# A change to a kernel

A Trainium2 kernel in Tile. Each change is traced through the code before it is run; then its result is given, and at the end why.

## The inputs

From the reference program:

~~~python
D_MODEL = 1024
BATCH = 1
SEQ = 1024
DEPTH = 2
N_META = 16
EPS = 1e-6
SSD_D_INNER = 2 * D_MODEL
SSD_HEAD_DIM = 64
SSD_HEADS = SSD_D_INNER // SSD_HEAD_DIM
SSD_GROUPS = 8
SSD_HPG = SSD_HEADS // SSD_GROUPS
SSD_STATE = 128
SSD_CONV = 4
SSD_CHUNK = 128
SSD_CONV_DIM = SSD_D_INNER + 2 * SSD_GROUPS * SSD_STATE
SSD_IN_DIM = SSD_D_INNER + SSD_CONV_DIM + SSD_HEADS
MLA_HEADS = 16
MLA_NOPE = 64
MLA_ROPE = 32
MLA_V = 64
MLA_QK = MLA_NOPE + MLA_ROPE
MLA_Q_RANK = 384
MLA_KV_RANK = 256
MLA_IN_DIM = MLA_Q_RANK + MLA_KV_RANK + MLA_ROPE
ROPE_THETA = 10000.0
ATTN_BLOCK = 128
D_FF = 4 * D_MODEL
N_SSD_LAYERS = (DEPTH + 1) // 2
N_MLA_LAYERS = DEPTH // 2
kernel_name = "hybrid_ssd_mla_meta_trunk"
_drawn_inputs = setup_inputs
def setup_inputs(seed: int = 0) -> dict:
    key = jax.random.key(seed)
    ks = jax.random.split(key, 24)
    f32 = jnp.float32
    def nrm(k, shape, fan_in):
        return jax.random.normal(k, shape, f32) * (fan_in ** -0.5)
    def gain(k, shape):
        return 1.0 + 0.02 * jax.random.normal(k, shape, f32)
    ns, nm = N_SSD_LAYERS, N_MLA_LAYERS
    dt0 = jnp.exp(jax.random.uniform(ks[7], (ns, SSD_HEADS), f32, np.log(1e-3), np.log(1e-1)))
    return {
        "x": jax.random.normal(ks[0], (BATCH, SEQ, D_MODEL), f32),
        "meta_tokens": jax.random.normal(ks[1], (N_META, D_MODEL), f32),
        "ln_mix": gain(ks[2], (DEPTH, D_MODEL)),
        "ln_mlp": gain(ks[3], (DEPTH, D_MODEL)),
        "ssd_w_in": nrm(ks[4], (ns, D_MODEL, SSD_IN_DIM), D_MODEL),
        "ssd_conv_w": nrm(ks[5], (ns, SSD_CONV, SSD_CONV_DIM), SSD_CONV),
        "ssd_conv_b": 0.02 * jax.random.normal(ks[6], (ns, SSD_CONV_DIM), f32),
        "ssd_dt_bias": dt0 + jnp.log(-jnp.expm1(-dt0)),
        "ssd_a_log": jnp.log(jax.random.uniform(ks[8], (ns, SSD_HEADS), f32, 1.0, 16.0)),
        "ssd_d": 1.0 + 0.1 * jax.random.normal(ks[9], (ns, SSD_HEADS), f32),
        "ssd_norm": gain(ks[10], (ns, SSD_D_INNER)),
        "ssd_w_out": nrm(ks[11], (ns, SSD_D_INNER, D_MODEL), SSD_D_INNER),
        "mla_w_in": nrm(ks[12], (nm, D_MODEL, MLA_IN_DIM), D_MODEL),
        "mla_q_a_norm": gain(ks[13], (nm, MLA_Q_RANK)),
        "mla_w_q_b": nrm(ks[14], (nm, MLA_Q_RANK, MLA_HEADS * MLA_QK), MLA_Q_RANK),
        "mla_kv_a_norm": gain(ks[15], (nm, MLA_KV_RANK)),
        "mla_w_kv_b": nrm(ks[16], (nm, MLA_KV_RANK, MLA_HEADS * (MLA_NOPE + MLA_V)), MLA_KV_RANK),
        "mla_q_norm": gain(ks[17], (nm, MLA_QK)),
        "mla_k_norm": gain(ks[18], (nm, MLA_QK)),
        "mla_w_out": nrm(ks[19], (nm, MLA_HEADS * MLA_V, D_MODEL), MLA_HEADS * MLA_V),
        "mlp_w_up": nrm(ks[20], (DEPTH, D_MODEL, D_FF), D_MODEL),
        "mlp_w_down": nrm(ks[21], (DEPTH, D_FF, D_MODEL), D_FF),
    }
def setup_inputs(seed=0):
    import zlib
    import numpy as np
    out = dict(_drawn_inputs(seed))
    spreads = {}
    factors = {'ln_mlp': 2.932,
     'ssd_norm': 3.664,
     'mla_q_a_norm': 8.0,
     'mla_kv_a_norm': 8.0,
     'mla_q_norm': 8.0,
     'mla_k_norm': 8.0}
    for name, (base, spread) in spreads.items():
        noise = np.random.default_rng([zlib.crc32(name.encode()), seed]).standard_normal(out[name].shape)
        drawn = base * np.exp(spread * noise) if base else spread * noise
        out[name] = __import__('jax').numpy.asarray(drawn.astype(out[name].dtype))
    for name, factor in factors.items():
        out[name] = (out[name] * factor).astype(out[name].dtype)
    return out
~~~

## The kernel

This version passes the check below. Parts that the changes do not touch are left out, as marked.

~~~python
import numpy as np
from contextlib import ExitStack
import concourse.bass as bass
import concourse.tile as tile
from concourse import mybir
from concourse.masks import make_identity
from concourse._compat import with_exitstack
F32 = mybir.dt.float32
F32R = mybir.dt.float32r
BF16 = mybir.dt.bfloat16
AF = mybir.ActivationFunctionType
ALU = mybir.AluOpType
AX = mybir.AxisListType
PSUM = bass.MemoryType.PSUM
DRAM = bass.MemoryType.DRAM
P = 128
D = 1024
KD = D // P
SEQ = 1024
META = 16
T = SEQ + META
# ... lines 22 to 27 stand in the diff
HPG = 4
HEADS = 32
CONVD = 4096
DFF = 4096
AH = 16
NOPE, ROPE, VD, QK = 64, 32, 64, 96
QR, KVR = 384, 256
NEG = -1.0e30
@with_exitstack
def trunk(ctx: ExitStack, tc, x, meta, ln_mix, ln_mlp, w_in, conv_w, conv_b, dt_bias, a_log, d_skip,
          ssd_norm, w_out, m_in, q_a_g, w_qb, kv_a_g, w_kvb, q_g, k_g, m_out, w_up, w_down,
          rope, out, dbg=None):
    nc = tc.nc
    V, S, G, PE = nc.vector, nc.scalar, nc.gpsimd, nc.tensor
    const = ctx.enter_context(tc.tile_pool(reuse_waits="tile", name="const", bufs=1))
    dram = ctx.enter_context(tc.tile_pool(reuse_waits="tile", name="dram", bufs=1, space=DRAM))
    right = ExitStack()
    actp = right.enter_context(tc.tile_pool(reuse_waits="tile", name="acts", bufs=1, side="right"))
    hn = actp.tile([P, KD, 2, T], F32R, name="hn")
    def x_rows(i):
        return meta if i == 0 else x[0, (i - 1) * P:i * P, :]
    xin_stack = ExitStack()
    xin = xin_stack.enter_context(tc.tile_pool(reuse_waits="tile", name="xin", bufs=4, side="right"))
    def x_load(i):
        xt = xin.tile([P, D], F32, name="xt")
        nc.sync.dma_start(xt[:CHUNKS[i][1], :], x_rows(i))
        return xt
    x_tiles = [x_load(i) for i in range(2)]
    g0 = xin.tile([P, D], F32, name="g0", bufs=1)
    nc.sync.dma_start(g0, ln_mix[0].partition_broadcast(P))
    x_tiles += [x_load(i) for i in range(2, 4)]
    ident = const.tile([P, P], F32, name="ident")
    make_identity(nc, ident)
    ones = const.tile([P, P], F32, name="ones")
    V.memset(ones, 1.0)
    tri = const.tile([P, P], F32, name="tri")
    G.affine_select(out=tri, in_=ones, compare_op=ALU.is_ge, fill=0.0, base=0,
                    pattern=[[1, P]], channel_multiplier=-1)
    mhalf = const.tile([P, 32], F32, name="mhalf")
    V.memset(mhalf, -0.5)
# ... lines 68 to 70 left out
    with tc.tile_pool(reuse_waits="tile", name="prows", bufs=1) as pr, \
            tc.tile_pool(reuse_waits="tile", name="prps", bufs=1, space=PSUM) as prps:
        rows = pr.tile([P, P], F32, name="rows")
        V.memset(rows, 0.0)
        for r0, src in ((R_MIX, ln_mix.rearrange("d (k p) -> (d k) p", p=P)),
# ... lines 76 to 80 left out
            nc.sync.dma_start(rows[r0:r0 + src.shape[0], :], src)
# ... lines 82 to 84 left out
        PE.transpose(tpp[:, 0, :], rows, ident)
        PE.transpose(tpp[:, 1, :], crow, ident)
        V.tensor_copy(prm, tpp[:, 0, :])
        V.tensor_scalar(cw, tpp[:, 1, :], 0.5, None, ALU.mult)
        V.tensor_scalar(prm[:, R_CB:R_CB + 32], prm[:, R_CB:R_CB + 32], 0.5, None, ALU.mult)
    def split_into(hi, lo, src, eng_hi, eng_lo):
        if eng_hi is S:
            S.copy(hi, src)
        else:
            eng_hi.tensor_copy(hi, src)
        eng_lo.tensor_tensor(lo, src, hi.bitcast(F32), ALU.subtract)
    def mm3(ps, pairs):
        n = len(pairs)
        for i, (whi, wlo, xhi, xlo) in enumerate(pairs):
            PE.matmul(ps, whi, xhi, start=i == 0, stop=False)
            PE.matmul(ps, whi, xlo, start=False, stop=False)
# ... lines 101 to 107 stand in the diff
        kt, m = src.shape[0] // P, src.shape[1]
        n = kt * m
        raw = wraw_pool.tile([P, WE], F32, name="wraw")
        nc.sync.dma_start(raw[:, :n].rearrange("p (k m) -> p k m", k=kt), src.rearrange("(k p) m -> p k m", p=P))
        hl = whl_pool.tile([P, 2, WE], F32R, name="whl")
        split_into(hl[:, 0, :n], hl[:, 1, :n], raw[:, :n], S, G)
        return [hl[:, i, :n].rearrange("p (k m) -> p k m", k=kt) for i in range(2)]
    def gain_split(h, row0, acts, sq_sum, pool, pieces):
        for k in range(KD):
            gn = prm[:, row0 + k:row0 + k + 1]
            for t0, n in pieces:
                ts = slice(t0, t0 + n)
                S.activation(acts[k][:, 0, ts], h[:, k, ts], AF.Copy, scale=gn)
                V.scalar_tensor_tensor(acts[k][:, 1, ts], h[:, k, ts], gn, acts[k][:, 0, ts].bitcast(F32),
                                       ALU.mult, ALU.subtract)
            for i, (t0, n) in enumerate(pieces):
                ts = slice(t0, t0 + n)
                if k == 0:
                    S.activation(sq_sum[:, ts], h[:, k, ts], AF.Square)
                else:
                    sq = pool.tile([P, 512], F32, name="sqk")[:, :n]
                    S.activation(sq, h[:, k, ts], AF.Square)
                    (V if k == KD - 1 or i == 0 else G).tensor_tensor(sq_sum[:, ts], sq_sum[:, ts], sq, ALU.add)
# ... lines 131 to 136 left out
    ssd = ExitStack()
    psm = ssd.enter_context(tc.tile_pool(reuse_waits="tile", name="psm", bufs=3, space=PSUM))
    psa = ssd.enter_context(tc.tile_pool(reuse_waits="tile", name="psa", bufs=2, space=PSUM))
    sp = ssd.enter_context(tc.tile_pool(reuse_waits="tile", name="sp", bufs=1))
    spb = ssd.enter_context(tc.tile_pool(reuse_waits="tile", name="spb", bufs=2))
    def proj_part(w, m, t0, n, evac):
        ps = psm.tile([P, 512], F32, name="psm")
# ... lines 144 to 148 left out
        for t0, n in THIRDS:
            proj_part(w, m, t0, n, evac)
    def x_chunk(i):
        c0, n = CHUNKS[i]
# ... lines 153 to 155 left out
        junk = xin.tile([P, D], F32, name="junk", bufs=1)
# ... lines 157 to 213 left out
    with tc.tile_pool(reuse_waits="tile", name="dtp", bufs=1) as dp:
# ... lines 215 to 231 left out
        done = 0
        for t0, n in THIRDS:
            if t0 == 0:
                for i in range(3):
                    x_chunk(i)
                done = 3
# ... lines 238 to 246 left out
        S.activation(e, e, AF.Exp, scale=-1.0)
# ... lines 248 to 269 left out
        for src, dst in ((v, dtk), (acs, ack)):
            ps = psa.tile([P, 9, HEADS], F32, name="tp")
# ... lines 272 to 283 left out
    spa = ssd.enter_context(tc.tile_pool(reuse_waits="tile", name="spa", bufs=2))
    def ssd_core(g, xT, bT, cT, zs):
        h0 = HPG * g
        gsq = spa.tile([P, T], F32, name="gsq")
        st = None
        for c, (c0, n) in enumerate(CHUNKS):
# ... lines 290 to 293 left out
            tp = psa.tile([P, 512], F32, name="tp")
# ... lines 295 to 341 left out
            sq = spa.tile([P, 2, P], F32, name="sq")
            S.activation(sq[:, :, :n], yc[:, :, :n], AF.Square)
            G.tensor_tensor(gsq[:, cs], sq[:, 0, :n], sq[:, 1, :n], ALU.add)
            yield
        srow = spa.tile([1, T], F32, name="srow", bufs=1)
        for t0, n in THIRDS:
            ps = psm.tile([P, 512], F32, name="psm")
            PE.matmul(ps[0:1, :n], ones[:, 0:1], gsq[:, t0:t0 + n], start=True, stop=True)
            S.copy(srow[:, t0:t0 + n], ps[0:1, :n])
# ... lines 351 to 353 left out
        V.tensor_scalar(gr, gr, 1.0 / 256.0, 4.0 * EPS, ALU.mult, ALU.add)
        G.tensor_tensor(gr, gr, mhalf[:TR, :TC], ALU.pow)
# ... lines 356 to 358 left out
    for g in range(GROUPS - 1):
        core = ssd_core(g, *cur)
        done = [0, 0]
        def between():
            done[0] += 1
            while done[1] * 6 < done[0] * 10:
                done[1] += 1
                next(core, None)
        cur = (*in_proj_bcx(g + 1, between), in_proj_z(g + 1, spa, between))
    right.close()
    right = ExitStack()
    hres = right.enter_context(tc.tile_pool(reuse_waits="tile", name="hres", bufs=1, side="right"))
    h = hres.tile([P, KD, T], F32, name="h")
    def out_cols(psp, name, acts, wsrc, m0, mn, pieces, first=False):
        whi, wlo = load_w(wsrc)
        for m in range(mn):
            ms = slice(m * P, (m + 1) * P)
            for t0, n in pieces:
                ts = slice(t0, t0 + n)
                ps = psp.tile([P, 512], F32, name=name)
                mm3(ps[:, :n], [(whi[:, k, ms], wlo[:, k, ms], a[:, 0, ts], a[:, 1, ts]) for k, a in enumerate(acts)])
                if first:
# ... lines 381 to 386 stand in the diff
        rb = spa.tile([P, T], F32, name="gsq")
        nc.sync.dma_start(rb, grs_d[g, :].partition_broadcast(P))
        raw = spa.tile([P, 2, T], F32, name="zs") if g % 2 == 0 else spb.tile([P, 2, T], F32, name="xT")
        nc.sync.dma_start(raw, gscr[g * 256:(g + 1) * 256, :].rearrange("(j p) t -> p j t", p=P))
        acts = []
        for j in range(2):
            k = 2 * g + j
            a = oap.tile([P, 2, T], F32R, name="oact")
            for t0, n in THIRDS:
                ts = slice(t0, t0 + n)
                V.scalar_tensor_tensor(raw[:, j, ts], raw[:, j, ts], prm[:, R_SN + k:R_SN + k + 1], rb[:, ts],
                                       ALU.mult, ALU.mult)
                split_into(a[:, 0, ts], a[:, 1, ts], raw[:, j, ts], S, G)
            acts.append(a)
# ... lines 401 to 407 stand in the diff
            xt = spb.tile([P, 3 + T], F32, name="pre")[:, :D]
            nc.sync.dma_start(xt[:n, :], x_rows(i))
            for b in range(2):
                ps = psm.tile([P, 4, P], F32, name="psm")
                for j in range(4):
                    PE.transpose(ps[:, j, :n], xt[:n, (4 * b + j) * P:(4 * b + j + 1) * P], ident[:n, :n])
                hs = h[:, 4 * b:4 * b + 4, c0:c0 + n]
                V.tensor_tensor(hs, hs, ps[:, :, :n], ALU.add)
            yield
    acts0 = ssd_acts(0)
    core = ssd_core(GROUPS - 1, *cur)
    outs = ssd_out(0, acts0, True)
    acts = ssd_acts(1)
    for i, _ in enumerate(core):
        if i in (1, 3):
            next(outs)
        if i == 4:
            outs = ssd_out(1, acts)
        if i in (5, 7):
            next(outs)
    res = residual()
    for g in range(2, GROUPS):
        for _ in ssd_out(g, ssd_acts(g)):
            next(res, None)
    for _ in res:
        pass
    ssd.close()
    oap_stack.close()
    if dbg == "ssd":
        for k in range(KD):
            nc.sync.dma_start(out[0, :, :].rearrange("t (k p) -> p k t", p=P)[:, k, :], h[:, k, META:])
        right.close()
        return
    def mlp(h, layer, pieces, tail=None):
        FC = 256
        with ExitStack() as st:
            ap_ = st.enter_context(tc.tile_pool(reuse_waits="tile", name="mact", bufs=KD))
            xs = [ap_.tile([P, 2, T], F32R, name="mx") for _ in range(KD)]
            one = st.enter_context(tc.tile_pool(reuse_waits="tile", name="mone", bufs=1))
            rb = one.tile([P, T], F32, name="rb")
            tp = st.enter_context(tc.tile_pool(reuse_waits="tile", name="mtmp", bufs=4))
            hp = st.enter_context(tc.tile_pool(reuse_waits="tile", name="mhid", bufs=4))
            pd = st.enter_context(tc.tile_pool(reuse_waits="tile", name="mpd", bufs=4, space=PSUM))
            pu = st.enter_context(tc.tile_pool(reuse_waits="tile", name="mpu", bufs=4, space=PSUM))
# ... lines 452 to 468 left out
            def up(c):
                hid = []
                for m in range(FC // P):
                    whi, wlo = load_w(w_up[layer, :, c * FC + m * P:c * FC + (m + 1) * P])
                    a = hp.tile([P, 2, T], F32R, name="hid")
                    for t0, n in pieces:
# ... lines 475 to 481 left out
                        split_into(a[:, 0, ts], a[:, 1, ts], r, S, G)
                    hid.append(a)
                return hid
            def down(c, hid, order):
                for m0 in (0, 4):
                    whi, wlo = load_w(w_down[layer, c * FC:(c + 1) * FC, m0 * P:(m0 + 4) * P])
                    for m, (t0, n) in order:
                        ms = slice(m * P, (m + 1) * P)
                        ts = slice(t0, t0 + n)
# ... lines 491 to 493 left out
                        V.tensor_tensor(h[:, m0 + m, ts], h[:, m0 + m, ts], ps[:, :n], ALU.add)
# ... lines 495 to 497 left out
            for c in range(nch):
                cur = up(c)
                if prev is not None:
                    down(c - 1, prev, order)
                prev = cur
            if tail is None:
                down(nch - 1, prev, order)
            else:
                tail(lambda p: down(nch - 1, prev, [(m, p) for m in range(KD)]), pieces)
    mlp(h, 0, THIRDS)
    if dbg == "mlp0":
        for k in range(KD):
            nc.sync.dma_start(out[0, :, :].rearrange("t (k p) -> p k t", p=P)[:, k, :], h[:, k, META:])
        right.close()
        return
    oscr = dram.tile([D, T], F32, name="oscr")
    hspill2 = dram.tile([P, KD, T], F32, name="hspill2")
    sums_d = dram.tile([AH, SEQ], F32, name="sums_d")
    rec_d = dram.tile([AH, SEQ], F32, name="rec_d")
    NQ = SEQ // P
# ... lines 518 to 524 stand in the diff
    tabs = lat_stack.enter_context(tc.tile_pool(reuse_waits="tile", name="tabs", bufs=1))
    cos2 = tabs.tile([P, 9, ROPE], F32, name="cos2")
    sin2 = tabs.tile([P, 9, ROPE], F32, name="sin2")
    qg = tabs.tile([P, QK], F32, name="qg")
    kg = tabs.tile([P, QK], F32, name="kg")
    idb = cst.tile([P, P], BF16, name="idb")
    maskb = cst.tile([P, 2 * P], BF16, name="maskb")
    maskq = cst.tile([P, P], F32, name="maskq")
    V.tensor_copy(idb, ident)
    nc.sync.dma_start(qg, q_g.partition_broadcast(P).rearrange("p o d -> p (o d)"))
    nc.sync.dma_start(kg, k_g.partition_broadcast(P).rearrange("p o d -> p (o d)"))
    gcol = cst.tile([QK, 2], F32, name="gcol")
    V.memset(gcol, 1.0)
    nc.sync.dma_start(gcol[:NOPE, 0:1], q_g.rearrange("o d -> d o")[:NOPE, :])
    nc.sync.dma_start(gcol[:NOPE, 1:2], k_g.rearrange("o d -> d o")[:NOPE, :])
# ... lines 540 to 561 stand in the diff
        V.tensor_copy(maskb[:, P:], mk)
        G.affine_select(out=maskq, in_=ng, compare_op=ALU.is_gt, fill=0.0, base=0,
                        pattern=[[1, P]], channel_multiplier=-1)
    with ExitStack() as st:
        sm = st.enter_context(tc.tile_pool(reuse_waits="tile", name="asm", bufs=1))
        sqp = st.enter_context(tc.tile_pool(reuse_waits="tile", name="asq", bufs=3))
        pt = st.enter_context(tc.tile_pool(reuse_waits="tile", name="apt", bufs=1, space=PSUM))
        pp = st.enter_context(tc.tile_pool(reuse_waits="tile", name="aps", bufs=4, space=PSUM))
        hsq = sm.tile([P, T], F32, name="hsq")
        sq = [sm.tile([P, T], F32, name=f"asq{i}") for i in range(2)]
        kpT = sm.tile([ROPE, T], F32, name="kpT")
        ap_ = st.enter_context(tc.tile_pool(reuse_waits="tile", name="aact", bufs=KD))
        xs = [ap_.tile([P, 2, T], F32R, name="ax") for _ in range(KD)]
        gain_split(h, R_MIX + KD, xs, hsq, sqp, THIRDS)
# ... lines 576 to 582 stand in the diff
        for m in range(6):
            mw = P if m < 5 else ROPE
            whi, wlo = load_w(m_in[0, :, m * P:m * P + mw])
            for t0, n in THIRDS:
                ts = slice(t0, t0 + n)
                ps = pp.tile([P, 512], F32, name="aps")
                mm3(ps[:mw, :n], [(whi[:, k, :], wlo[:, k, :], xs[k][:, 0, ts], xs[k][:, 1, ts])
                                  for k in range(KD)])
                if m == 5:
                    V.tensor_copy(kpT[:, ts], ps[:ROPE, :n])
                    continue
                if m in (0, 3):
                    S.activation(sq[m // 3][:, ts], ps[:, :n], AF.Square)
                else:
                    sqt = sqp.tile([P, 512], F32, name="sqk")[:, :n]
                    S.activation(sqt, ps[:, :n], AF.Square)
                    G.tensor_tensor(sq[m // 3][:, ts], sq[m // 3][:, ts], sqt, ALU.add)
                dst = qlat[m] if m < 3 else kvlat[m - 3]
                gn = prm[:, R_QA + m:R_QA + m + 1]
                S.activation(dst[:, 0, ts], ps[:, :n], AF.Copy, scale=gn)
# ... lines 603 to 627 stand in the diff
            k2 = sm.tile([P, 9, ROPE], F32, name=f"k2{w_}")[pr_, cs_, :]
            V.tensor_tensor(kr, pe[pr_, cs_, :], bc(rh, nn, ROPE), ALU.mult)
            V.tensor_tensor(k2, kr, kr, ALU.mult)
            V.tensor_reduce(sp_, k2, AX.X, ALU.add)
            V.tensor_scalar(sp_, sp_, 1.0 / QK, EPS, ALU.mult, ALU.add)
            V.tensor_tensor(ek[pr_, cs_], sp_, msk, ALU.mult)
            V.tensor_tensor(kr, kr, kg[pr_, NOPE:].unsqueeze(1).to_broadcast([nn, w_, ROPE]), ALU.mult)
            V.tensor_tensor(kpe[pr_, cs_, :], kr, cos2[pr_, cs_, :], ALU.mult)
            V.tensor_tensor(k2[:, :, 0:hd], kr[:, :, hd:], sin2[pr_, cs_, 0:hd], ALU.mult)
            V.tensor_tensor(k2[:, :, hd:], kr[:, :, 0:hd], sin2[pr_, cs_, hd:], ALU.mult)
# ... lines 638 to 643 stand in the diff
    qTl = [hb.tile([P, SEQ], F32R, name=f"qTl{i}") for i in range(NB)]
    kTh = [hb.tile([P, T], F32R, name=f"kTh{i}") for i in range(NB)]
    kTl = [hb.tile([P, T], F32R, name=f"kTl{i}") for i in range(NB)]
    NV, VW = 3, VD + 2
    vh = [hb.tile([P, 9, 2, VW], F32R, name=f"vh{i}") for i in range(NV)]
    vl = [hb.tile([P, 9, 2, VD], F32R, name=f"vl{i}") for i in range(NV)]
    for i in range(NB):
        G.memset(kTh[i][QK:QK + 1, :].bitcast(F32), 1.0)
    for i in range(NV):
        G.memset(vh[i][:, :, :, VD:].bitcast(F32), 1.0)
    sml = att.enter_context(tc.tile_pool(reuse_waits="tile", name="asml", bufs=2))
    ptl = att.enter_context(tc.tile_pool(reuse_waits="tile", name="aptl", bufs=3))
    fin = att.enter_context(tc.tile_pool(reuse_waits="tile", name="afin", bufs=2))
    pst = att.enter_context(tc.tile_pool(reuse_waits="tile", name="pst", bufs=2, space=PSUM))
    ppv = att.enter_context(tc.tile_pool(reuse_waits="tile", name="ppv", bufs=1, space=PSUM))
    ppj = att.enter_context(tc.tile_pool(reuse_waits="tile", name="ppj", bufs=5, space=PSUM))
    kq_tiles = {}
    def proj_tok(ps, lat, w, c0, n):
        k_n = len(lat)
        for i in range(k_n):
            xh, xl = lat[i][:, 0, c0:c0 + n], lat[i][:, 1, c0:c0 + n]
            PE.matmul(ps, xh, w[0][:, i, :], start=i == 0, stop=False)
            PE.matmul(ps, xh, w[1][:, i, :], start=False, stop=False)
            PE.matmul(ps, xl, w[0][:, i, :], start=False, stop=i == k_n - 1)
    def prep_kv(p):
        wkv = load_w(w_kvb[0, :, p * 256:(p + 1) * 256])
# ... lines 670 to 682 stand in the diff
            S.copy(kt[:n, cs_, :, :NOPE], ps[:n, :w_, :, :NOPE])
            for i, c in enumerate(grp):
                vdh, vdl = vhp[:n, c, :, :VD], vlp[:n, c, :, :]
# ... lines 686 to 693 stand in the diff
            G.tensor_tensor(kq, kq, mhalf[pr_, 0:2 * w_].rearrange("p (c j) -> p c j", j=2), ALU.pow)
# ... lines 695 to 751 stand in the diff
            np_ = -(-nk // 512)
            step = 2 * (-(-nk // (2 * np_)))
            mx = sml.tile([P, 4], F32, name="mx", bufs=4)
            for b in range(np_):
                k0 = b * step
                n = min(step, nk - k0)
                ps = ppj.tile([P, 512], F32, name="ppj")
                last = b == np_ - 1
# ... lines 760 to 801 stand in the diff
                S.activation(pf[:n, :w_], ps[:n, :w_], AF.Exp, scale=float(QK) ** -0.5)
                (S.copy if c % 2 else V.tensor_copy)(ph[:n, :w_], pf[:n, :w_])
# ... lines 804 to 810 stand in the diff
        rc = fin.tile([P, NQ], F32, name="rc")
        nc.sync.dma_start(rc, sums_d[hh, :].rearrange("(p i) -> p i", i=NQ))
        V.reciprocal(rc, rc)
# ... lines 814 to 862 stand in the diff
        return
    mlp(h, 1, HALVES)
    with tc.tile_pool(reuse_waits="tile", name="oo", bufs=3) as oo, tc.tile_pool(name="opt", bufs=4, space=PSUM) as opt:
        for c in range(NQ):
            ot = oo.tile([P, D], F32, name="ot")
            for b in range(2):
                ps = opt.tile([P, 4, P], F32, name="otp")
                for i in range(4):
                    PE.transpose(ps[:, i, :], h[:, 4 * b + i, META + c * P:META + (c + 1) * P], ident)
                if b:
                    S.copy(ot[:, 512:], ps.rearrange("p i q -> p (i q)"))
                else:
                    V.tensor_copy(ot[:, :512], ps.rearrange("p i q -> p (i q)"))
            nc.sync.dma_start(out[0, c * P:(c + 1) * P, :], ot)
# ... lines 877 to 879 left out
def rope_table():
    inv = (1.0 / (10000.0 ** (np.arange(0, ROPE, 2, dtype=np.float32) / np.float32(ROPE)))).astype(np.float32)
# ... lines 882 to 884 left out
def kernel(**inputs):
# ... lines 886 to 890 left out
    host["rope"] = rope_table()
    for name, a in host.items():
        arrays[f"in_{name}_dram"] = a
        args.append(nc.dram_tensor(f"in_{name}_dram", a.shape, mybir.dt.from_np(a.dtype), kind="ExternalInput").ap())
    args.append(nc.dram_tensor("out_0_dram", (1, SEQ, D), F32, kind="ExternalOutput").ap())
# ... lines 896 to 899 left out
~~~

## The check

Each version is built for the chip and then run in the instruction-level simulator with its race detector on. The run must end, and the outputs must be finite and agree with the reference within bounds. A version can fail by a data race, a semaphore race, a deadlock, NaN or inf, wrong values, a read of memory that it has not written, or a refusal by the build. The simulator fills memory that was never written with NaN and refuses most reads of bytes that still belong to an earlier tile. Tile gives a tile its slot at its first write; tiles of one tag take their slots in the order in which the code first writes them, while other ready work may be reordered; a deadlock over slots is found when the kernel is built.

## Change 1, to the kernel above

~~~diff
--- before.py
+++ after.py
@@ -22,6 +22,7 @@
 EPS = 1e-6
 THIRDS = [(0, 348), (348, 346), (694, 346)]
 HALVES = [(META, 512), (META + 512, 512)]
+KCHUNKS = [(P * i, P) for i in range(SEQ // P)] + [(SEQ, META)]
 CHUNKS = [(0, META)] + [(META + P * i, P) for i in range(SEQ // P)]
 INNER = 2048
 GROUPS = 8
@@ -101,7 +102,7 @@
             PE.matmul(ps, wlo, xhi, start=False, stop=i == n - 1)
     def bc(ap, n, rep):
         return ap.unsqueeze(2).to_broadcast([n, ap.shape[1], rep])
-    WE = 1024
+    WE = 1152
     wraw_pool = ctx.enter_context(tc.tile_pool(reuse_waits="tile", name="wraw", bufs=2))
     whl_pool = ctx.enter_context(tc.tile_pool(reuse_waits="tile", name="whl", bufs=2))
     def load_w(src):
@@ -381,6 +382,7 @@
                     S.copy(h[:, m0 + m, ts], ps[:, :n])
                 else:
                     V.tensor_tensor(h[:, m0 + m, ts], h[:, m0 + m, ts], ps[:, :n], ALU.add)
+                yield
     oap_stack = ExitStack()
     oap = oap_stack.enter_context(tc.tile_pool(reuse_waits="tile", name="oacts", bufs=4, side="right"))
     def ssd_acts(g):
@@ -401,7 +403,9 @@
         return acts
     def ssd_out(g, acts, first=False):
         for m0 in (0, 4):
-            out_cols(psm, "psm", acts, w_out[0, g * 256:(g + 1) * 256, m0 * P:(m0 + 4) * P], m0, 4, THIRDS, first)
+            for _ in out_cols(psm, "psm", acts, w_out[0, g * 256:(g + 1) * 256, m0 * P:(m0 + 4) * P],
+                              m0, 4, THIRDS, first):
+                pass
             yield
     def residual():
         for i, (c0, n) in enumerate(CHUNKS):
@@ -518,7 +522,7 @@
     att = ExitStack()
     cst = att.enter_context(tc.tile_pool(reuse_waits="tile", name="acst", bufs=1))
     kpe = cst.tile([P, 9, ROPE], F32, name="kpe")
-    eq = cst.tile([P, 9], F32, name="eq")
+    eq = cst.tile([P, NQ], F32, name="eq")
     ek = cst.tile([P, 9], F32, name="ek")
     rkv = cst.tile([P, 9], F32, name="rkv")
     lat_stack = ExitStack()
@@ -540,22 +544,26 @@
     qcos = cst.tile([P, NQ, ROPE], F32, name="qcos")
     qsin = cst.tile([P, NQ, ROPE], F32, name="qsin")
     hd = ROPE // 2
+    KSPANS = ((slice(0, P), slice(0, 8), P), (slice(0, META), slice(8, 9), META))
     with tc.tile_pool(reuse_waits="tile", name="atmp", bufs=1) as tp:
         rp = tp.tile([P, 9, ROPE], F32, name="rp")
-        nc.sync.dma_start(rp[:META, 0, :], rope[0:META, :])
-        nc.sync.dma_start(rp[:, 1:9, :], rope[META:T, :].rearrange("(c p) d -> p c d", p=P))
+        nc.sync.dma_start(rp[:, 0:8, :], rope[0:SEQ, :].rearrange("(c p) d -> p c d", p=P))
+        nc.sync.dma_start(rp[:META, 8, :], rope[SEQ:T, :])
+        rq = tp.tile([P, NQ, ROPE], F32, name="rq")
+        nc.sync.dma_start(rq, rope[META:T, :].rearrange("(c p) d -> p c d", p=P))
         ng = tp.tile([P, P], F32, name="ng")
         V.memset(ng, NEG)
         mk = tp.tile([P, P], F32, name="mk")
-        for pr_, cs_ in ((slice(0, META), slice(0, 1)), (slice(0, P), slice(1, 9))):
+        for pr_, cs_, _ in KSPANS:
             V.tensor_copy(cos2[pr_, cs_, 0:hd], rp[pr_, cs_, 0:hd])
             V.tensor_copy(cos2[pr_, cs_, hd:], rp[pr_, cs_, 0:hd])
             V.tensor_scalar(sin2[pr_, cs_, 0:hd], rp[pr_, cs_, hd:], -1.0, None, ALU.mult)
             V.tensor_copy(sin2[pr_, cs_, hd:], rp[pr_, cs_, hd:])
         qgr = qg[:, NOPE:].unsqueeze(1).to_broadcast([P, NQ, ROPE])
-        V.tensor_tensor(qcos, cos2[:, 1:9, :], qgr, ALU.mult)
-        V.tensor_tensor(qsin[:, :, 0:hd], sin2[:, 1:9, 0:hd], qgr[:, :, hd:], ALU.mult)
-        V.tensor_tensor(qsin[:, :, hd:], sin2[:, 1:9, hd:], qgr[:, :, 0:hd], ALU.mult)
+        V.tensor_tensor(qcos[:, :, 0:hd], rq[:, :, 0:hd], qgr[:, :, 0:hd], ALU.mult)
+        V.tensor_tensor(qcos[:, :, hd:], rq[:, :, 0:hd], qgr[:, :, hd:], ALU.mult)
+        V.scalar_tensor_tensor(qsin[:, :, 0:hd], rq[:, :, hd:], -1.0, qgr[:, :, hd:], ALU.mult, ALU.mult)
+        V.tensor_tensor(qsin[:, :, hd:], rq[:, :, hd:], qgr[:, :, 0:hd], ALU.mult)
         V.tensor_copy(maskb[:, 0:P], ng)
         G.affine_select(out=mk, in_=ng, compare_op=ALU.is_gt, fill=0.0, base=0,
                         pattern=[[-1, P]], channel_multiplier=1)
@@ -576,7 +584,6 @@
         nc.sync.dma_start(hspill2[:, :, META:], h[:, :, META:])
         right.close()
         prep_stack = ExitStack()
-        wk = prep_stack.enter_context(tc.tile_pool(reuse_waits="tile", name="awk", bufs=2, side="right"))
         latp = prep_stack.enter_context(tc.tile_pool(reuse_waits="tile", name="alat", bufs=1, side="right"))
         kvlat = [latp.tile([P, 2, T], F32R, name=f"kvl{i}") for i in range(KVR // P)]
         qlat = [latp.tile([P, 2, T], F32R, name=f"ql{i}") for i in range(QR // P)]
@@ -603,25 +610,28 @@
                 V.scalar_tensor_tensor(dst[:, 1, ts], ps[:, :n], gn, dst[:, 0, ts].bitcast(F32),
                                        ALU.mult, ALU.subtract)
         tok = []
-        for i, src in enumerate((hsq, sq[0], sq[1])):
-            ps = pt.tile([P, 4 * 8 + P], F32, name=f"ptk{i}")
-            for c, (c0, n) in enumerate(CHUNKS):
-                PE.matmul(ps[:n, 4 * c:4 * c + P], src[:, c0:c0 + n], ones, start=True, stop=True)
-            tok.append(ps[:, 0:36].rearrange("p (c f) -> p c f", f=4)[:, :, 0])
+        for b, sets in enumerate((((hsq, CHUNKS[1:]), (sq[0], CHUNKS[1:])), ((hsq, KCHUNKS), (sq[1], KCHUNKS)))):
+            ps = pt.tile([P, 2, 4 * 8 + P], F32, name=f"ptk{b}")
+            for i, (src, chunks) in enumerate(sets):
+                for c, (c0, n) in enumerate(chunks):
+                    PE.matmul(ps[:n, i, 4 * c:4 * c + P], src[:, c0:c0 + n], ones, start=True, stop=True)
+                tok.append(ps[:, i, 0:36].rearrange("p (c f) -> p c f", f=4)[:, :, 0])
         pe = pt.tile([P, 9, ROPE], F32, name="pe")
-        for c, (c0, n) in enumerate(CHUNKS):
+        for c, (c0, n) in enumerate(KCHUNKS):
             PE.transpose(pe[:n, c, :], kpT[:, c0:c0 + n], ident[:ROPE, :ROPE])
-        for pr_, cs_, nn in ((slice(0, META), slice(0, 1), META), (slice(0, P), slice(1, 9), P)):
+        msq = sm.tile([P, NQ], F32, name="msq")
+        V.tensor_scalar(msq, tok[0][:, 0:NQ], EPS / D, EPS * EPS, ALU.mult, ALU.add)
+        V.scalar_tensor_tensor(eq, tok[1][:, 0:NQ], 1.0 / QR, msq, ALU.mult, ALU.add)
+        V.tensor_scalar(eq, eq, EPS, None, ALU.mult)
+        for pr_, cs_, nn in KSPANS:
             w_ = cs_.stop - cs_.start
             def small(name):
                 return sm.tile([P, 9], F32, name=f"{name}{w_}")[pr_, cs_]
             msh, rh, msk, sqk, sp_ = [small(n_) for n_ in ("msh", "rh", "msk", "sqk", "spe")]
-            V.tensor_scalar(msh, tok[0][pr_, cs_], 1.0 / D, EPS, ALU.mult, ALU.add)
+            V.tensor_scalar(msh, tok[2][pr_, cs_], 1.0 / D, EPS, ALU.mult, ALU.add)
             G.tensor_tensor(rh, msh, mhalf[pr_, 0:w_], ALU.pow)
             V.tensor_scalar(msh, msh, EPS, None, ALU.mult)
-            V.scalar_tensor_tensor(eq[pr_, cs_], tok[1][pr_, cs_], 1.0 / QR, msh, ALU.mult, ALU.add)
-            V.tensor_scalar(eq[pr_, cs_], eq[pr_, cs_], EPS, None, ALU.mult)
-            V.scalar_tensor_tensor(msk, tok[2][pr_, cs_], 1.0 / KVR, msh, ALU.mult, ALU.add)
+            V.scalar_tensor_tensor(msk, tok[3][pr_, cs_], 1.0 / KVR, msh, ALU.mult, ALU.add)
             G.tensor_tensor(rkv[pr_, cs_], msk, mhalf[pr_, 0:w_], ALU.pow)
             V.tensor_tensor(sqk, msk, rkv[pr_, cs_], ALU.mult)
             kr = sm.tile([P, 9, ROPE], F32, name=f"kr{w_}")[pr_, cs_, :]
@@ -638,6 +648,7 @@
             V.tensor_tensor(kpe[pr_, cs_, :], kpe[pr_, cs_, :], k2, ALU.add)
             V.tensor_tensor(kpe[pr_, cs_, :], kpe[pr_, cs_, :], bc(sqk, nn, ROPE), ALU.mult)
     lat_stack.close()
+    wk = prep_stack.enter_context(tc.tile_pool(reuse_waits="tile", name="awk", bufs=2, side="right"))
     hb = att.enter_context(tc.tile_pool(reuse_waits="tile", name="hb", bufs=1))
     NB = 3
     qTh = [hb.tile([P, SEQ], F32R, name=f"qTh{i}") for i in range(NB)]
@@ -670,13 +681,13 @@
         kt = kq_tiles["k", p] = wk.tile([P, 9, 2, QK], F32, name="kt")
         ksq = sml.tile([P, 9, 2], F32, name="ksq")
         vhp, vlp = vh[p % NV], vl[p % NV]
-        for grp in ([0], [1, 2], [3, 4], [5, 6], [7, 8]):
-            n = CHUNKS[grp[0]][1]
+        for grp in ([0, 1], [2, 3], [4, 5], [6, 7], [8]):
+            n = KCHUNKS[grp[0]][1]
             w_ = len(grp)
             cs_ = slice(grp[0], grp[0] + w_)
             ps = ppj.tile([P, 2, 2, P], F32, name="ppj")
             for i, c in enumerate(grp):
-                proj_tok(ps[:n, i, :, :], kvlat, wkv, CHUNKS[c][0], n)
+                proj_tok(ps[:n, i, :, :], kvlat, wkv, KCHUNKS[c][0], n)
             sq = wk.tile([P, 2, 2, QK], F32, name="sqt", bufs=2)
             S.activation(sq[:n, :w_, :, :NOPE], ps[:n, :w_, :, :NOPE], AF.Square)
             V.tensor_reduce(ksq[:n, cs_, :], sq[:n, :w_, :, :NOPE], AX.X, ALU.add)
@@ -686,8 +697,8 @@
                 S.activation(vdh, ps[:n, i, :, NOPE:], AF.Copy, scale=rkv[:n, c:c + 1])
                 V.scalar_tensor_tensor(vdl, ps[:n, i, :, NOPE:], rkv[:n, c:c + 1], vdh.bitcast(F32),
                                        ALU.mult, ALU.subtract)
-            yield
-        for pr_, cs_, n in ((slice(0, META), slice(0, 1), META), (slice(0, P), slice(1, 9), P)):
+            yield 0.66 * w_
+        for pr_, cs_, n in KSPANS:
             w_ = cs_.stop - cs_.start
             kq = ksq[pr_, cs_, :]
             V.scalar_tensor_tensor(kq, kq, 1.0 / QK, bc(ek[pr_, cs_], n, 2), ALU.mult, ALU.add)
@@ -695,57 +706,59 @@
             for j in range(2):
                 V.tensor_tensor(kt[pr_, cs_, j, :NOPE], kt[pr_, cs_, j, :NOPE], bc(ksq[pr_, cs_, j], n, NOPE), ALU.mult)
                 G.tensor_tensor(kt[pr_, cs_, j, NOPE:], kpe[pr_, cs_, :], bc(ksq[pr_, cs_, j], n, ROPE), ALU.mult)
-        yield
-    def prep_q(p):
-        wq = load_w(w_qb[0, :, p * 192:(p + 1) * 192])
-        qt = kq_tiles["q", p] = wk.tile([P, NQ, 2, QK], F32, name="qt")
-        qsq = sml.tile([P, NQ, 2], F32, name="qsq")
-        for b in range(NQ // 2):
-            ps = ppj.tile([P, 2, 192], F32, name="ppj")
-            for i in range(2):
-                proj_tok(ps[:, i, :], qlat, wq, META + (2 * b + i) * P, P)
-            sq = wk.tile([P, 2, 2, QK], F32, name="sqt", bufs=2)
-            psv = ps.rearrange("p c (j d) -> p (c j) d", d=QK)
-            S.activation(sq.rearrange("p c j d -> p (c j) d"), psv, AF.Square)
-            V.tensor_reduce(qsq[:, 2 * b:2 * b + 2, :], sq, AX.X, ALU.add)
-            S.copy(qt[:, 2 * b:2 * b + 2, :, :].rearrange("p c j d -> p (c j) d"), psv)
-            yield
-        V.scalar_tensor_tensor(qsq, qsq, 1.0 / QK, bc(eq[:, 1:9], P, 2), ALU.mult, ALU.add)
-        G.tensor_tensor(qsq, qsq, mhalf[:, 0:16].rearrange("p (c j) -> p c j", j=2), ALU.pow)
-        for j in range(2):
+        yield 0
+    QH = 4
+    def prep_q(r):
+        wq = load_w(w_qb[0, :, r * QH * QK:(r + 1) * QH * QK])
+        qt = kq_tiles["q", r] = wk.tile([P, NQ, QH, QK], F32, name="qt", bufs=1)
+        qsq = sml.tile([P, NQ, QH], F32, name="qsq")
+        for c in range(NQ):
+            ps = ppj.tile([P, QH, QK], F32, name="ppj")
+            proj_tok(ps, qlat, wq, META + c * P, P)
+            sq = wk.tile([P, QH, QK], F32, name="sqt", bufs=2)
+            S.activation(sq, ps, AF.Square)
+            V.tensor_reduce(qsq[:, c, :], sq, AX.X, ALU.add)
+            S.copy(qt[:, c, :, :], ps)
+            yield 1.47
+        V.scalar_tensor_tensor(qsq, qsq, 1.0 / QK, bc(eq, P, QH), ALU.mult, ALU.add)
+        G.tensor_tensor(qsq, qsq, mhalf.rearrange("p (c j) -> p c j", j=QH), ALU.pow)
+        for j in range(QH):
             tr = wk.tile([P, NQ, ROPE], F32, name="tr", bufs=1)
             qr = qt[:, :, j, NOPE:]
             G.tensor_tensor(tr[:, :, 0:hd], qr[:, :, hd:], qsin[:, :, 0:hd], ALU.mult)
             G.tensor_tensor(tr[:, :, hd:], qr[:, :, 0:hd], qsin[:, :, hd:], ALU.mult)
             G.tensor_tensor(qr, qr, qcos, ALU.mult)
             G.tensor_tensor(qr, qr, tr, ALU.add)
-        qtv = qt.rearrange("p c j d -> p (c j) d")
-        V.tensor_tensor(qtv, qtv, bc(qsq.rearrange("p c j -> p (c j)"), P, QK), ALU.mult)
-        yield
+            if j % 2:
+                qtv = qt[:, :, j - 1:j + 1, :]
+                for c in (0, 4):
+                    V.tensor_tensor(qtv[:, c:c + 4], qtv[:, c:c + 4],
+                                    qsq[:, c:c + 4, j - 1:j + 1].unsqueeze(3).to_broadcast([P, 4, 2, QK]), ALU.mult)
+        yield 0
     def prep_head(hh):
-        j, s = hh % 2, hh % NB
-        kt, qt = kq_tiles["k", hh // 2], kq_tiles["q", hh // 2]
-        for grp in ([0], [1, 2, 3, 4], [5, 6, 7, 8]):
+        j, jq, s = hh % 2, hh % QH, hh % NB
+        kt, qt = kq_tiles["k", hh // 2], kq_tiles["q", hh // QH]
+        for grp in ([0, 1, 2, 3], [4, 5, 6, 7], [8]):
             ps = ppj.tile([P, 512], F32, name="ppj")
-            c0 = CHUNKS[grp[0]][0]
+            c0 = KCHUNKS[grp[0]][0]
             w_ = 0
             for c in grp:
-                n = CHUNKS[c][1]
+                n = KCHUNKS[c][1]
                 PE.transpose(ps[:QK, w_:w_ + n], kt[:n, c, j, :], ident[:n, :n])
                 w_ += n
             S.activation(kTh[s][:QK, c0:c0 + w_], ps[:QK, :w_], AF.Copy, scale=gcol[:, 1:2])
             V.scalar_tensor_tensor(kTl[s][:QK, c0:c0 + w_], ps[:QK, :w_], gcol[:, 1:2],
                                    kTh[s][:QK, c0:c0 + w_].bitcast(F32), ALU.mult, ALU.subtract)
-            yield
+            yield 0.3
         for b in range(2):
             ps = ppj.tile([P, 512], F32, name="ppj")
             for i in range(4):
-                PE.transpose(ps[:QK, i * P:(i + 1) * P], qt[:, 4 * b + i, j, :], ident)
+                PE.transpose(ps[:QK, i * P:(i + 1) * P], qt[:, 4 * b + i, jq, :], ident)
             bs = slice(b * 512, (b + 1) * 512)
             S.activation(qTh[s][:QK, bs], ps[:QK, :], AF.Copy, scale=gcol[:, 0:1])
             V.scalar_tensor_tensor(qTl[s][:QK, bs], ps[:QK, :], gcol[:, 0:1], qTh[s][:QK, bs].bitcast(F32),
                                    ALU.mult, ALU.subtract)
-            yield
+            yield 0.3
         mcol = sml.tile([P, NQ], F32, name="mcol")
         for i in range(NQ):
             nk = META + P * (i + 1)
@@ -760,42 +773,43 @@
                 PE.matmul(ps[:, :n], qTh[s][:QK, i * P:(i + 1) * P], kTh[s][:QK, k0:k0 + n], start=True, stop=True)
                 V.tensor_reduce(mx[:, b:b + 1], ps[:, :n - P if last else n], AX.X, ALU.max)
                 if last:
-                    junk = sml.tile([P, P], F32, name="junk")
+                    junk = sml.tile([P, P], F32, name="junk", bufs=1)
                     V.tensor_tensor_reduce(out=junk, in0=ps[:, n - P:n], in1=maskq, scale=1.0, scalar=mx[:, b:b + 1],
                                            op0=ALU.add, op1=ALU.max,
                                            accum_out=mcol[:, i:i + 1] if np_ == 1 else mx[:, np_:np_ + 1])
             if np_ > 1:
                 V.tensor_reduce(mcol[:, i:i + 1], mx[:, :np_ + 1], AX.X, ALU.max)
-            yield
+            yield 0.3
         ps = ppj.tile([P, P], F32, name="ppj")
         PE.transpose(ps[:NQ, :], mcol, ident)
-        mrow = sml.tile([NQ, P], F32R, name="mrow")
+        mrow = sml.tile([NQ, P], F32R, name="mrow", bufs=1)
         V.tensor_scalar(mrow, ps[:NQ, :], -1.0, None, ALU.mult)
         nc.sync.dma_start(qTh[s][QK:QK + 1, :].bitcast(F32).rearrange("o (i q) -> o i q", i=NQ), mrow.bitcast(F32))
-        yield
+        yield 0.1
     def attend(hh):
         p, j, s = hh // 2, hh % 2, hh % NB
         vhp, vlp = vh[p % NV], vl[p % NV]
         ou = fin.tile([P, SEQ], F32, name="ou")
         for half in range(2):
             po = ppv.tile([P, 512], F32, name="ppv")
-            kbs = list(range(0, 5 + 4 * half))
-            for c in kbs:
-                c0, n = CHUNKS[c]
-                d = c - 1 - 4 * half
-                x0 = 0 if d < 0 else min(P * d, 256)
+            p0 = META + 512 * half
+            nkb = 5 + 4 * half
+            for c in range(nkb):
+                c0, n = KCHUNKS[c]
+                x0 = max(0, c0 - p0)
+                if 64 < 512 - x0 < 256:
+                    x0 = 256
                 w_ = 512 - x0
                 ks_, qs_ = slice(c0, c0 + n), slice(512 * half + x0, 512 * half + 512)
-                diag = c > 0 and d >= 0
+                off = p0 + x0 - c0
+                diag = off < P
                 ps = pst.tile([P, 512], F32, name="pst")
                 PE.matmul(ps[:n, :w_], kTh[s][:QK, ks_], qTl[s][:QK, qs_], start=True, stop=False)
                 PE.matmul(ps[:n, :w_], kTl[s][:QK, ks_], qTh[s][:QK, qs_], start=False, stop=False)
                 PE.matmul(ps[:n, :w_], kTh[s][:QK + 1, ks_], qTh[s][:QK + 1, qs_], start=False, stop=not diag)
                 if diag:
-                    if d == 3:
-                        PE.matmul(ps[:, 0:2 * P], idb, maskb, start=False, stop=True)
-                    else:
-                        PE.matmul(ps[:, 0:P], idb, maskb[:, P:], start=False, stop=True)
+                    mw = min(w_, P - off)
+                    PE.matmul(ps[:n, :mw], idb[:, :n], maskb[:, P + off:P + off + mw], start=False, stop=True)
                 ph = ptl.tile([P, 512], F32R, name="ph")
                 pl = ptl.tile([P, 512], F32R, name="pl")
                 pf = ptl.tile([P, 512], F32, name="pf")
@@ -804,7 +818,7 @@
                 (V if c % 3 == 1 else G).tensor_tensor(pl[:n, :w_], pf[:n, :w_], ph[:n, :w_].bitcast(F32), ALU.subtract)
                 PE.matmul(po[:VW, x0:], vhp[:n, c, j, :], ph[:n, :w_], start=c == 0, stop=False)
                 PE.matmul(po[:VD, x0:], vlp[:n, c, j, :], ph[:n, :w_], start=False, stop=False)
-                PE.matmul(po[:VW, x0:], vhp[:n, c, j, :], pl[:n, :w_], start=False, stop=c == kbs[-1])
+                PE.matmul(po[:VW, x0:], vhp[:n, c, j, :], pl[:n, :w_], start=False, stop=c == nkb - 1)
                 yield
             S.copy(ou[:VD + 1, 512 * half:512 * half + 512], po[:VD + 1, :])
         nc.sync.dma_start(sums_d[hh:hh + 1, :], ou[VD:VD + 1, :])
@@ -814,49 +828,67 @@
         nc.sync.dma_start(rec_d[hh, :].rearrange("(p i) -> p i", i=NQ), rc)
         for half in range(2):
             hs = slice(512 * half, 512 * half + 512)
-            rb = fin.tile([VD, 512], F32, name="rb", bufs=1)
+            rb = ptl.tile([P, 512], F32, name="pf")[:VD, :]
             nc.sync.dma_start(rb, rec_d[hh, hs].partition_broadcast(VD))
             G.tensor_tensor(ou[:VD, hs], ou[:VD, hs], rb, ALU.mult)
         nc.sync.dma_start(oscr[hh * VD:(hh + 1) * VD, META:], ou[:VD, :])
-    def interleave(main, side, n_main, n_side):
-        done = 0
-        for i, _ in enumerate(main):
-            while done * n_main < (i + 1) * n_side:
-                next(side, None)
-                done += 1
-        for _ in side:
-            pass
     def chain(*gens):
         for g in gens:
             yield from g
-    for _ in chain(prep_q(0), prep_kv(0), prep_q(1), prep_kv(1), prep_head(0), prep_head(1)):
-        pass
-    for hh in range(AH):
-        side, n_side = [], 0
-        if hh // 2 + 2 < AH // 2:
-            side.append((prep_q if hh % 2 else prep_kv)(hh // 2 + 2))
-            n_side += 5 if hh % 2 else 6
-        if hh + 2 < AH:
-            side.append(prep_head(hh + 2))
-            n_side += 14
-        interleave(attend(hh), chain(*side), 14, n_side)
-    prep_stack.close()
-    att.close()
-    hres1 = ctx.enter_context(tc.tile_pool(reuse_waits="tile", name="hres1", bufs=1, side="right"))
-    h = hres1.tile([P, KD, T], F32, name="h1")
-    nc.sync.dma_start(h[:, :, META:], hspill2[:, :, META:])
-    with tc.tile_pool(reuse_waits="tile", name="oa1", bufs=4) as oap, tc.tile_pool(name="or1", bufs=3) as orp, \
-            tc.tile_pool(reuse_waits="tile", name="ops", bufs=4, space=PSUM) as ops:
+    def paced(main, n_main, side, total):
+        side = list(side)
+        spent = 0.0
+        for i, _ in enumerate(main):
+            while side and side[0][0] <= i + 1 and spent * n_main < (i + 1) * total:
+                step = next(side[0][1], None)
+                if step is None:
+                    side.pop(0)
+                else:
+                    spent += step
+        for _, gen in side:
+            for _ in gen:
+                pass
+    def out_proj():
+        nonlocal h
+        prep_stack.close()
+        hres1 = ctx.enter_context(tc.tile_pool(reuse_waits="tile", name="hres1", bufs=1, side="right"))
+        h = hres1.tile([P, KD, T], F32, name="h1")
+        nc.sync.dma_start(h[:, :, META:], hspill2[:, :, META:])
+        oap = oacts.enter_context(tc.tile_pool(reuse_waits="tile", name="oa1", bufs=3, side="right"))
+        orp = oacts.enter_context(tc.tile_pool(reuse_waits="tile", name="or1", bufs=2, side="right"))
         for kk in range(4):
             acts = []
             for k in (2 * kk, 2 * kk + 1):
                 raw = orp.tile([P, SEQ], F32, name="oraw")
                 nc.sync.dma_start(raw, oscr[k * P:(k + 1) * P, META:])
                 a = oap.tile([P, 2, T], F32R, name="oact")
-                split_into(a[:, 0, META:], a[:, 1, META:], raw, S, G)
+                for t0, n in HALVES:
+                    split_into(a[:, 0, t0:t0 + n], a[:, 1, t0:t0 + n], raw[:, t0 - META:t0 - META + n], S, G)
                 acts.append(a)
             for m0 in (0, 4):
-                out_cols(ops, "ops", acts, m_out[0, kk * 256:(kk + 1) * 256, m0 * P:(m0 + 4) * P], m0, 4, HALVES)
+                for _ in out_cols(ppj, "ppj", acts, m_out[0, kk * 256:(kk + 1) * 256, m0 * P:(m0 + 4) * P],
+                                  m0, 4, HALVES):
+                    yield 1.3
+    oacts = ExitStack()
+    outs = out_proj()
+    for _ in chain(prep_q(0), prep_kv(0), prep_kv(1), prep_head(0), prep_head(1)):
+        pass
+    CH, CK, CQ, NS = 4.2, 5.9, 11.8, 14
+    NW = AH // QH
+    for r in range(NW):
+        h0 = QH * r
+        main = chain(*[attend(h0 + i) for i in range(QH)])
+        if r < NW - 1:
+            side = ((0, prep_head(h0 + 2)), (0, prep_kv(2 * r + 2)), (NS, prep_head(h0 + 3)), (NS, prep_q(r + 1)),
+                    (2 * NS, prep_head(h0 + 4)), (2 * NS, prep_kv(2 * r + 3)), (3 * NS, prep_head(h0 + 5)))
+            paced(main, NS * QH, side, 4 * CH + 2 * CK + CQ)
+        else:
+            side = ((0, prep_head(h0 + 2)), (NS, prep_head(h0 + 3)), (NS, (next(outs) for _ in range(48))))
+            paced(main, NS * QH, side, 2 * CH + 48 * 1.3)
+    for _ in outs:
+        pass
+    att.close()
+    oacts.close()
     if dbg == "mla":
         for k in range(KD):
             nc.sync.dma_start(out[0, :, :].rearrange("t (k p) -> p k t", p=P)[:, k, :], h[:, k, META:])
~~~

### Trace

1. Hunks in order.
- `KCHUNKS`: nine key chunks, 128-wide from 0, then (1024, 16).
- `WE` 1024 to 1152, in tags `wraw` and `whl`.
- `out_cols` becomes a generator; `ssd_out` drains it.
- `eq` becomes [P, 8]; `rp` and the tables are re-based, with a new tile `rq`.
- Pool `awk` opens later.
- `ptk0..2` become two tiles of two sets each; `tok` gets four entries.
- `prep_kv` is regrouped; `prep_q` covers four heads, with `qt` at bufs=1.
- `prep_head` is regrouped; `junk` and `mrow` drop to bufs=1.
- `attend` gets new geometry and mask; `rb` moves to tag `pf`.
- `paced` replaces `interleave`; `out_proj` runs inside the last attention window on `ppj`.

2. `out_cols` callers. `ssd_out` iterates it fully before its own `yield`, and `out_proj` iterates it too. No printed call is left that would create the generator and drop it. It reads `h` from the enclosing scope, and `nonlocal h` rebinds that name before the first `out_cols` step, so the adds go to `h1`.

3. Weight tile. `prep_q` loads 384 x 384: kt=3, m=384, n=1152 = `WE`. `prep_kv` needs 2*256=512, and `m_in` needs 8*128=1024. All fit.

4. Rope tables. `rq` holds rows 16..1039 for the queries. `qcos` low is cos*qg low, and high is cos*qg high. `qsin` low is sin * -1 * qg high, as `sin2` low carried the minus sign. `rp[:, 0:8]` and `rp[:META, 8]` are exactly the ranges that `KSPANS` reads. The values match the old formulas.

5. Statistics. `ps` is [P, 2, 160] fp32 = 1280 B, one bank. Each matmul writes columns 4c..4c+127, and the last ends at 160. Does `start=True` of the second set damage the first? The Trainium skill (PSUM) says it clears bits over the bank, not data; nothing accumulates afterwards, so column 4c keeps its sum. `tok[0]` and `tok[1]` are read only at columns 0:8, all 128 partitions written; `tok[2]` and `tok[3]` at column 8 are read only on 16 partitions. `eq` = EPS*(s1/QR + s0*EPS/D + EPS²), the old value. The `scalar_tensor_tensor` has one PSUM input, the other being `msq` in SBUF. PSUM there is 3+4 banks.

6. Key layout. `prep_kv` group [0,1] has n=128; [8] has n=16, w_=1. Spans 0:8 and 8:9 match `rkv`, `ek` and `kpe`. `prep_head` writes `kTh` columns 0..511, 512..1023, 1024..1039: all 1040, at absolute positions, so the unchanged maximum loop still reads the right keys.

7. `attend`, half 0, p0=16:
- c=0: x0=0, off=16, mask columns 144..255, mw=112.
- c=1: x0=112, off=0, mw=128.
- c=2: x0=240, off=0.
- c=3: x0=368 gives width 144, so x0=256, off=-112, mw=min(256,240)=240, mask 16..255.
- c=4: x0=496, w_=16, off=0, mw=16.

Half 1, p0=528: c=3 has off=144, no mask; c=4 off=16; c=7 x0=256, off=-112; c=8 n=16, x0=496, off=0. `maskb[:, P+y]` is NEG where k > y. The key is c0+k and the query p0+x0+x', so masked means k > off+x', which is the column used. Negative y falls in `maskb[:, 0:P]`, all NEG. The last query of half 0 is position 527, inside chunk 4, so five chunks suffice; for half 1 it is 1039, inside chunk 8. `idb[:, :n]` has K=128, M=16 for the last one, consistent with `ps[:n]`.

8. Accumulation in `po`. c=0 has x0=0 in both halves, so `start` covers all 512 columns and 66 rows. Later matmuls omit `start` and add on set bits. `ph`, `pl` and `pf` are read only at [:n, :w_], the region written. This closes.

9. `prep_q`. `ps` [P,4,96] = 1536 B. Head columns (4r+j)*96 match `jq = hh % QH`. `mhalf` has 32 columns = 8*4. The final multiply uses [P,4,2,96] against a broadcast of `qsq`: three free dims. The Trainium skill (DVE scalar operands) gives the tensor-tensor layout three 3-D patterns; with partitions carried by the channel count (SBUF page), three free dims fit. j=1 scales heads 0,1 after their rotations; j=3 scales heads 2,3.

10. Pacing. Does `prep_head(h0+2)` finish before `attend(h0+2)` is issued at main step 29? `prep_head` spends 5*0.3+8*0.3+0.1=4.0 units, `prep_kv` 5.94, `prep_q` 11.76. Budget per step is 40.4/56=0.72, so head h0+2 ends near step 6. `prep_head(h0+3)` is gated at 14, ends at 13.94 units, near step 20, before 43. The rest drains by the window's end, ahead of the next `attend`. In the last window 8.0 units are spent soon after the gate at 14. `yield 0` is not `None`, so no generator is popped early.

11. Manual slots. `prep_head(h0+3)` rewrites slot h0%3; at i=13 `attend(h0)` has made its 14th yield (5+9), after all its reads. The same holds for h0+4 at 28 and h0+5 at 42. `prep_kv(2r+3)` rewrites the `vh` slot of pair 2r, gated at 28 after both heads. `prep_kv(2r+2)` takes the slot of pair 2r-1, attended in the previous window. `qt` at bufs=1: `prep_q(r+1)` follows `prep_head(h0+3)`, the last reader. `kt` at bufs=2 gives 2r+2 the slot of 2r, whose heads are already prepared. No cycle.

12. `out_proj`. Its first step closes `prep_stack` after `prep_head(15)`. It yields 4*2*4*2=64 times; 48 are taken in the window, ending kk=2, which reads `oscr` rows 512..767 = heads 8..11, finished. kk=3 is issued only after heads 12..15 store. `next(outs)` in the generator expression cannot be exhausted at 48. `hres1` and `oacts` are on the right, `att` on the left, so their closing orders do not cross.

13. `rb` in tag `pf` (3 slots): two are held until the multiply by `ou`, which depends on the earlier `ou` copy, the reciprocal and the DMAs. The next head's `pf` tiles come later in code, so nothing upstream waits on them. PSUM is 2+1+5=8 banks.

14. SBUF in attention, padded to 32 B. `const`: 2688 for visible tiles plus `prm` and `cw` taken as 512 each. Weights 9216+18432=27648. `acst` 4672. `hb` 24576+24960+14304+13824=77664. `asml` 1664. `aptl` 18432. `afin` 8256. Left: 141024. Right: `alat` 41600, `awk` 13824+12288+3072+1024=30208. Total 212832 against about 208 KiB. The old total was about 96 bytes less: +3072 weights, +128 `qsq`, -32 `eq`, -1024 `junk`/`mrow`, -2048 `rb`. It fits, but very closely, with the shapes of left-out `const` tiles assumed. Output phase on the right: 33280+24960+8192=66432, below 71808. The SSD and MLP phases gain 3072 bytes; their totals cannot be formed since tile lines are left out.

15. Weighing. No ordering or value fault was found. The riskiest new accesses are the reused head slots under pacing, closed by `side[0][0] <= i + 1` with 14 yields per head, and the shifted mask, closed by `maskb[:, P + off:P + off + mw]`. The remaining doubt is SBUF space, where the attention total is very close and other phases are partly unseen. The forecast is a pass.

Verdict before the run: it passes the check (chance of passing: 86 in 100).

### Result

The version passed the check.

## Why change 1 passed

A near version produced NaN or inf:

~~~text
NonfiniteError: dt.float32@pst_23364_set:[[512, 128], [1, 512]]_acted has 4 nonfinite elements, 0.006103515625%
~~~

From that version to this one (the hunks that bear on the fault; 3 others are left out):

~~~diff
--- before.py
+++ after.py
@@ -837,13 +837,16 @@
             yield from g
     def paced(main, n_main, side, total):
+        side = list(side)
         spent = 0.0
         for i, _ in enumerate(main):
-            while spent * n_main < (i + 1) * total:
-                step = next(side, None)
+            while side and side[0][0] <= i + 1 and spent * n_main < (i + 1) * total:
+                step = next(side[0][1], None)
                 if step is None:
-                    break
-                spent += step
-        for _ in side:
-            pass
+                    side.pop(0)
+                else:
+                    spent += step
+        for _, gen in side:
+            for _ in gen:
+                pass
     def out_proj():
         nonlocal h
@@ -871,5 +874,5 @@
     for _ in chain(prep_q(0), prep_kv(0), prep_kv(1), prep_head(0), prep_head(1)):
         pass
-    CH, CK, CQ = 4.2, 5.9, 11.8
+    CH, CK, CQ, NS = 4.2, 5.9, 11.8, 14
     NW = AH // QH
     for r in range(NW):
@@ -877,10 +880,10 @@
         main = chain(*[attend(h0 + i) for i in range(QH)])
         if r < NW - 1:
-            side = chain(prep_head(h0 + 2), prep_kv(2 * r + 2), prep_head(h0 + 3), prep_q(r + 1),
-                         prep_head(h0 + 4), prep_kv(2 * r + 3), prep_head(h0 + 5))
-            paced(main, 14 * QH, side, 4 * CH + 2 * CK + CQ)
+            side = ((0, prep_head(h0 + 2)), (0, prep_kv(2 * r + 2)), (NS, prep_head(h0 + 3)), (NS, prep_q(r + 1)),
+                    (2 * NS, prep_head(h0 + 4)), (2 * NS, prep_kv(2 * r + 3)), (3 * NS, prep_head(h0 + 5)))
+            paced(main, NS * QH, side, 4 * CH + 2 * CK + CQ)
         else:
-            side = chain(prep_head(h0 + 2), prep_head(h0 + 3), (next(outs) for _ in range(48)))
-            paced(main, 14 * QH, side, 2 * CH + 48 * 1.3)
+            side = ((0, prep_head(h0 + 2)), (NS, prep_head(h0 + 3)), (NS, (next(outs) for _ in range(48))))
+            paced(main, NS * QH, side, 2 * CH + 48 * 1.3)
     for _ in outs:
         pass
~~~

`kTh`, `kTl`, `qTh` and `qTl` have NB = 3 slots, so `prep_head(15)` rewrites the slot that `attend(12)` reads. These are fixed tiles; from the code, dependencies follow the order of issue, so a rewrite issued before the old reads is ordered and simply gives them another head's data. The order of the Python generators must therefore be right.

The near version had only a spending budget. In the last window that is (2*4.2 + 48*1.3)/56 = 70.8/56 = 1.264 per step. `prep_head(14)` costs 4.0, so at i = 3 (budget 5.06) `prep_head(15)` starts. It issues its three key groups and the first query half while `attend(12)` has made 4 of its 14 yields. The next three blocks (i = 4 to 6) read head 15's keys and queries against head 12's maximum in row QK; head 15's last step, at i = 6, then rewrites that row too. The subtraction no longer bounds the score and `AF.Exp` overflows. The message fits: 4 nonfinite elements of 128 x 512 = 65536, in an activated `pst` tile. It does not name the head, so head 12 is likely.

The other windows, at 40.4/56 = 0.721 per step, start heads h0+3, h0+4 and h0+5 near steps 14, 36 and 50, at or after their limits of 14, 28 and 42.

Here `side[0][0] <= i + 1` with `(NS, prep_head(h0 + 3))` holds head 15 until the 14th yield.

On a chip. No chip run of this version is shown, and a pass in the simulator leaves that open.

The trace in hindsight. The forecast was right. Steps 10 and 11 decided it: they count 5+9 = 14 yields, match each gate to the slot it frees, and step 15 names `side[0][0] <= i + 1` as the closing line. The near version's NaN or inf supports that choice. 

Recounted: 4.0, 5.94 and 11.76 units, 64 yields of `out_proj` with 48 ending kk=2, mask columns 16..255 for c=3, and 212832 bytes of about 208 KiB.

Step 14 took `prm` and `cw` as 512 bytes each from left-out lines and could not form the SSD and MLP totals; the pass settles that all phases fit in the build. Step 10 gave little room to the last window, whose rate is 1.264, where the ungated version breaks.

To carry over. When preparation is interleaved with consumers over hand-indexed slots, work out for every window, the last with its different budget included, at which main step each producer starts, and compare it with the last read of the slot it rewrites.
